# A change to a kernel

A Trainium2 kernel in raw Bass. Each change is traced through the code before it is run; then its result is given, and at the end why.

## The inputs

From the reference program:

~~~python
D_MODEL = 1024
BATCH = 1
SEQ = 256
DEPTH = 2
F32 = jnp.float32
PLE_DIM = 256
EPS = 1e-6
NEG = -1e30
TINY = 1e-30
SSD_W = D_MODEL
SSD_HEAD_DIM = 64
SSD_H = SSD_W // SSD_HEAD_DIM
SSD_G = 2
SSD_HG = SSD_H // SSD_G
SSD_N = 128
SSD_CONV = 5
SSD_XBC = SSD_W + 2 * SSD_G * SSD_N
SSD_CHUNK = 64
HG_W = D_MODEL
HG_HEAD_DIM = 128
HG_H = HG_W // HG_HEAD_DIM
HG_CHUNK = 16
ML_W = D_MODEL
ML_HEAD_DIM = 128
ML_H = ML_W // ML_HEAD_DIM
ML_CHUNK = 64
N_BRANCH = 3
D_FF = 2816
FFN_CONV = 3
IN_SIZES = (SSD_W, SSD_XBC, 2 * SSD_H,
            HG_W, 2 * HG_W, HG_W, HG_W,
            ML_W, ML_W, ML_W, 2 * ML_H, 2 * ML_H, ML_W,
            N_BRANCH * D_MODEL)
N_IN = sum(IN_SIZES)
DEPTH_2 = 1
MIX_WIDTH = D_MODEL
ATTN_WIDTH = MIX_WIDTH // 2
POOL_WIDTH = MIX_WIDTH - ATTN_WIDTH
N_DIFF_HEADS = 4
DIFF_HEAD_DIM = ATTN_WIDTH // (2 * N_DIFF_HEADS)
DIFF_VALUE_DIM = 2 * DIFF_HEAD_DIM
ROT_DIM = DIFF_HEAD_DIM // 4
ROPE_THETA = 500000.0
Q_BLOCK = 128
TOP_K_IN_GROUP = 2
def setup_inputs(seed=0):
    out = dict(first_inputs(seed))
    for name, value in second_inputs(seed + 1).items():
        if name != "x":
            out[name + "_2"] = value
    return out
def setup_inputs(seed=0):
    import zlib
    import numpy as np
    out = dict(_drawn_inputs(seed))
    spreads = {}
    factors = {'ssd_d': 6.849,
     'ssd_norm_g': 3.826,
     'hg_lb_raw': 5.278,
     'hg_norm_g': 6.539,
     'ml_i_bias': 8.0,
     'ml_norm_g': 7.413,
     'norm_ffn_g': 2.998,
     'ffn_conv_b': 3.005,
     'norm1_g_2': 8.0,
     'lambda_q1_2': 8.0,
     'lambda_k1_2': 8.0,
     'lambda_q2_2': 3.501,
     'lambda_k2_2': 8.0,
     'subln_g_2': 8.0,
     'pool_scale_2': 4.29,
     'norm2_g_2': 6.824,
     'b_router_group_2': 8.0,
     'b_router_expert_2': 8.0,
     'final_g_2': 2.957}
    for name, (base, spread) in spreads.items():
        noise = np.random.default_rng([zlib.crc32(name.encode()), seed]).standard_normal(out[name].shape)
        drawn = base * np.exp(spread * noise) if base else spread * noise
        out[name] = jnp.asarray(drawn.astype(out[name].dtype))
    for name, factor in factors.items():
        out[name] = (out[name] * factor).astype(out[name].dtype)
    return out
~~~

## The kernel

This version passes the check below. Parts that the changes do not touch are left out, as marked.

~~~python
from contextlib import ExitStack
import numpy as np
import concourse.bass as bass
from concourse import mybir
F32 = mybir.dt.float32
U32 = mybir.dt.uint32
F32R = mybir.dt.float32r
I32 = mybir.dt.int32
ONE_BITS = 0x3F800000
ALU = mybir.AluOpType
ACT = mybir.ActivationFunctionType
AX_X = mybir.AxisListType.X
P = 128
D = 1024
S = 256
KC = D // P
T = S // P
DEPTH = 2
# ... lines 19 to 27 left out
UC = 2 * P
UNIT = KC * UC
RING = 3
ERING = 6
GBANKS = 3
KINDS = (["rows"] + ["z"] * 4 + ["xbc"] * 6 + ["hf"] * 8 + ["hq"] * 4 + ["hi"] * 4 + ["hg"] * 4
# ... lines 34 to 52 stand in the diff
EARLY = [n for n, kind in enumerate(KINDS) if kind in ("z", "xbc", "hf", "hq", "hi", "hg")]
SPLIT = EARLY + [n for n, kind in enumerate(KINDS) if kind in ("up", "down")]
SPLITS = len(SPLIT)
NTH_SPLIT = {n: i for i, n in enumerate(SPLIT)}
assert UNITS % RING == 0 and USES % GBANKS == 0
USES_PER_BANK = USES // GBANKS
PAR = {}
_at = 0
for _name, _n in (("mix_g", 8), ("conv_w", 60), ("conv_b", 12), ("ssd_d", 8), ("ssd_g", 8), ("hg_g", 8),
                  ("ml_g", 8), ("ffn_g", 8), ("fconv_w", 132), ("fconv_b", 44), ("row_b", 1), ("a_log", 1),
                  ("lb_raw", 32), ("lb_mask", 2), ("p", 512)):
    PAR[_name] = _at
    _at += _n
NPAR = _at
# ... lines 67 to 73 stand in the diff
HEADS2, HD2 = 4, 64
GROUPS, PER_GROUP = 4, 8
# ... lines 76 to 82 stand in the diff
PAR2 = {}
_at = 0
for _name, _n in (("c", 8), ("b_ada", 48), ("fin1_g", 8), ("n1_g", 8), ("n2_g", 8), ("fin2_g", 8), ("sub_g", 1),
                  ("pool_s", 4), ("lam", 4), ("w_pool", 512), ("b_route", 36)):
    PAR2[_name] = _at
    _at += _n
NPAR2 = _at
# ... lines 90 to 96 stand in the diff
WIN_ORDER = (6, 7, 0, 1, 2, 3, 4, 5)
# ... lines 98 to 102 left out
def constants2():
# ... lines 104 to 109 left out
    cos, sin = np.cos(ang).astype(np.float32), np.sin(ang).astype(np.float32)
    ct, sn, rot = np.ones((P, S), np.float32), np.zeros((P, S), np.float32), np.zeros((P, P), np.float32)
# ... lines 112 to 119 left out
    for g in range(4):
        w = 2 << g
        left, right = w // 2, w - 1 - w // 2
# ... lines 123 to 129 stand in the diff
    i = np.arange(P)
# ... lines 131 to 140 left out
    put("mb", np.concatenate([zero, np.where(s >= t, 0, NEG).astype(np.float32)], 1))
# ... lines 142 to 147 stand in the diff
        self.sem, self.per, self.credit = sem, per_layer, credit
    def at(self, lay, n):
        return lay * self.per + (self.credit + n)
class Steps:
    def __init__(self, eng, sem):
        self.eng, self.sem, self.n = eng, sem, 0
    def done(self, ins):
        ins.then_inc(self.sem, 1)
        self.n += 1
    def wait(self, back=0):
        self.eng.wait_ge(self.sem, self.n - back)
def program(nc, stream, par_d, con_d, x_d, par2_d, con2_d, out, upto=None):
    ctx = ExitStack()
    with ctx:
# ... lines 162 to 165 left out
        with nc.sbuf_tensor("ring", [P, RING, UNIT], F32) as ring, nc.sbuf_tensor("arena", [P, 130, S], F32) as arena:
            pass
        ring_r = sb("ring_r", [P, RING, UNIT], F32R)
        as_r, at = {}, 0
# ... lines 170 to 174 left out
        with nc.sbuf_tensor("u", [P, KC, S], F32) as u:
# ... lines 176 to 179 left out
        rows = sb("rows", [96, S])
# ... lines 181 to 191 left out
        mod = sb("mod", [P, 80])
# ... lines 193 to 195 left out
        lb = sb("lb", [P, 3, 16])
# ... lines 197 to 203 left out
        def flat(at, n):
            return arena[:, at:at + n, :].rearrange("p c s -> p (c s)")
# ... lines 206 to 218 left out
        Q2, K2, V2, U2, V2T, O2, P2 = 0, 4, 8, 12, 16, 20, 24
# ... lines 220 to 225 stand in the diff
        banks = [ctx.enter_context(nc.psum_tensor(f"bank{i}", [P, 512], F32)) for i in range(8)]
        G, A = banks[:GBANKS], banks[GBANKS:]
# ... lines 228 to 236 left out
        def high(n):
            i = NTH_SPLIT[n]
            return flat_r((WHI1[i % 3] if i < len(EARLY) else WHI[(i - len(EARLY)) % 3]), KC)
        def half(x, m, which):
            return x.rearrange("p (n two m) -> p n two m", two=2, m=m)[:, :, which, :]
        def cn(name, a, b):
            return con[:, CON[name] + a:CON[name] + b]
        def pc(name, i=0):
            return par[:, PAR[name] + i:PAR[name] + i + 1]
        def c2(name, a, b):
            at = CON2[name]
            return flat(CON2_AT, 7)[:, at + a:at + b]
        def p2(name, i=0, n=1):
            at = PAR2[name]
            return flat(PAR2_AT, 3)[:, at + i:at + i + n]
        def signal(name, per_layer, credit=0):
            return Signal(sem(name), per_layer, credit)
        landed = [sem(f"weights_landed{i}") for i in range(RING)]
# ... lines 255 to 257 left out
        unit_done = signal("unit_done", UNITS)
        freed = [signal(f"bank{i}_read", USES_PER_BANK) for i in range(GBANKS)]
# ... lines 260 to 263 left out
        u_ready = signal("u_ready", 16)
# ... lines 265 to 329 left out
        whi_ok = signal("weights_high_ready", SPLITS)
        wlo_ok = signal("weights_low_ready", SPLITS)
# ... lines 332 to 338 left out
        par2_in = sem("par2_landed")
        cs_ok = sem("silu_c_ready")
        ada_cp, ada_mm = sem("modulation_rows_copied"), sem("modulation_columns_ready")
# ... lines 342 to 361 left out
        def done2(m):
            return unit_done.sem, B2 + m + 1
        def landed2(m):
            return landed[m % RING], 16 * ((B2 + m) // RING + 1)
        def e_slot(m):
            n = m % ERING
            if n < ERING - RING:
# ... lines 369 to 386 stand in the diff
                sched.append((f"rows{n // 3}", 0))
# ... lines 388 to 408 left out
        for i in range(24):
            if i >= 4:
                sched.append(("products", mq + i))
# ... lines 412 to 423 stand in the diff
        sched += [("ho", 1), ("products", gh), ("hnorm", 0), ("products", gh + 1), ("mvt", 0),
# ... lines 425 to 435 left out
        sched += [("products", bh), ("products", bh + 1), ("products", bh + 2), ("mlnorm", 0), ("read", bh),
                  ("mlturn", 0), ("products", bh + 3), ("read", bh + 1), ("read", bh + 2), ("read", bh + 3)]
# ... lines 438 to 444 stand in the diff
# ... lines 445 to 454 left out
        SECOND = ("ada", "attn", "dense")
        second = not upto or upto in SECOND
        n_layers = DEPTH if second else 1
# ... lines 458 to 465 stand in the diff
# ... lines 466 to 474 left out
        def _(sp):
# ... lines 476 to 486 left out
            if second:
# ... lines 488 to 492 left out
                with sp.Fori(1, EXPERTS) as i:
                    for r in range(ERING):
                        sp.wait_ge(unit_done.sem, i * ERING + (B2 + MOE + r - ERING + 1))
                        sp.dma_start(e_slot(r), stream[i * ERING + (B2 + MOE + r)]).then_inc(e_landed[r], 16)
            if not upto or upto == "dense":
                sp.wait_ge(y2_fin, 2)
                sp.dma_start(out, flat(0, KC)).then_inc(stored, 16)
# ... lines 500 to 505 stand in the diff
# ... lines 506 to 519 left out
                for k in range(ML_H):
                    if k >= 4:
                        pool.wait_ge(marg.sem, marg.at(lay, k - 3))
# ... lines 523 to 529 stand in the diff
        def _(pe):
# ... lines 531 to 533 left out
            def unit(lay, n):
                kind = KINDS[n]
                sub = (n - OF["down"]) % 3 if kind == "down" else 0
# ... lines 537 to 547 stand in the diff
# ... lines 548 to 564 left out
                if kind == "rows":
                    for k in range(KC):
                        pe.wait_ge(u_ready.sem, u_ready.at(lay, k + 1))
# ... lines 568 to 574 stand in the diff
                        if not late:
                            pe.wait_ge(freed[use % GBANKS].sem, freed[use % GBANKS].at(lay, use // GBANKS))
                        for part, (xx, wx) in enumerate(((uhi, whi), (ulo, whi), (uhi, wlo))):
                            if part == 2 and i == 0:
                                pe.wait_ge(wlo_ok.sem, wlo_ok.at(lay, NTH_SPLIT[n] + 1))
                            for k in range(4):
                                mm = pe.matmul(G[use % GBANKS][:, :], xx[:, 4 * late + k, i * P:(i + 1) * P], wx[:, k, :],
                                               start=(not late and part == k == 0), stop=(late == 1 and part == 2 and k == 3),
# ... lines 583 to 589 stand in the diff
# ... lines 590 to 609 left out
                else:
                    for c in range(2):
                        for k in range(KC):
# ... lines 613 to 618 stand in the diff
# ... lines 619 to 621 left out
# ... lines 622 to 627 stand in the diff
# ... lines 628 to 764 left out
            def norm2(n):
                for c in range(KC):
                    if c % 2 == 0:
                        pe.wait_ge(sq_ready.sem, sq_ready.at(DEPTH, 4 * (n - 1) + c // 2 + 1))
                    mm = pe.matmul(A[4][:, 0:S], ones, arena[:, SQ + c, :], start=(c == 0), stop=(c == KC - 1))
                mm.then_inc(ss_ready.sem, 1)
            def gemm2(m, x):
# ... lines 772 to 779 left out
                mm.then_inc(unit_done.sem, 1)
            pe.wait_ge(con_in, 16)
            for lay in range(n_layers):
                for kind, k in sched:
# ... lines 784 to 819 stand in the diff
# ... lines 820 to 822 left out
                    for g in (2 * n, 2 * n + 1):
# ... lines 824 to 829 stand in the diff
# ... lines 830 to 833 left out
# ... lines 834 to 844 stand in the diff
# ... lines 845 to 853 left out
            def values(hd):
# ... lines 855 to 866 left out
# ... lines 867 to 875 stand in the diff
# ... lines 876 to 1032 left out
            def moe_units(first, e_gate, e_down, start):
                six, rest = first
# ... lines 1035 to 1041 stand in the diff
                    at = rest + n
# ... lines 1043 to 1076 left out
        def _(act):
            st = Steps(act, act_step)
            def unit(lay, n):
                kind, j = KINDS[n], n - OF[KINDS[n]]
# ... lines 1081 to 1087 stand in the diff
                        act.activation(hvtok[:, i, j // 2 * 512:j // 2 * 512 + 512], G[use % GBANKS][:, :], ACT.Copy)\
                            .then_inc(freed[use % GBANKS].sem, 1)
# ... lines 1090 to 1119 left out
            def rstd_of(src, log, outp, n, ready):
# ... lines 1121 to 1131 stand in the diff
                        if k == 1:
                            act.wait_ge(*evac(lay, OF["out"] + j))
# ... lines 1134 to 1139 left out
                    act.wait_ge(ss_ready.sem, ss_ready.at(lay, k + 1))
# ... lines 1141 to 1146 stand in the diff
                                       ACT.Copy).then_inc(uhi_ok.sem, 1)
# ... lines 1148 to 1212 left out
                elif kind == "mlnorm":
                    act.wait_ge(mcen.sem, mcen.at(lay, 1))
                    act.activation(flat(SQ, KC), flat(HSUM, KC), ACT.Square).then_inc(msq.sem, 1)
                    act.wait_ge(mvar.sem, mvar.at(lay, 1))
# ... lines 1217 to 1226 stand in the diff
                        .then_inc(hhi_ok.sem, 1)
                elif kind == "hid":
                    act.wait_ge(*evac(lay, OF["up"] + k))
                    act.activation(arena[:, FT[k % 2], :], arena[:, FT[k % 2], :], ACT.Silu).then_inc(silu_ok.sem, 1)
            def norm2(n):
                x = h[:].rearrange("p c s -> p (c s)")
                for j in range(4):
                    if n == 1:
# ... lines 1235 to 1270 stand in the diff
                    for c in range(2):
# ... lines 1272 to 1274 left out
                                       accum_out=small[:, 16 + n:17 + n]).then_inc(sc_exp, 1)
# ... lines 1276 to 1281 stand in the diff
                st.done(act.activation(flat(O2 + 2 * n, 2), G[n][:, :], ACT.Copy))
# ... lines 1283 to 1351 left out
        def _(dve):
# ... lines 1353 to 1372 left out
            def unit(lay, n):
# ... lines 1374 to 1383 left out
                if kind == "up":
# ... lines 1385 to 1391 stand in the diff
                    o = h[:, 2 * j:2 * j + 2, :].rearrange("p c s -> p (c s)")
                    tt(o, bank[:, :], o, ALU.add).then_inc(f.sem, 1)
                elif kind == "bs":
                    dve.wait_ge(*evac(lay, n - 1))
# ... lines 1396 to 1416 left out
            def item(kind, k, lay):
                if kind in ("unit", "read"):
                    unit(lay, k)
                elif kind == "norm":
# ... lines 1421 to 1424 left out
                    for c in range(KC):
                        stt(u[:, c, :], x[:, c, :], pc(("mix_g", "ffn_g")[k], c), rstd[:, 1, 0, :], ALU.mult, ALU.mult)\
                            .then_inc(u_ready.sem, 1)
                    for j in range(4):
                        dve.wait_ge(uhi_ok.sem, uhi_ok.at(lay, 4 * k + j + 1))
                        x = u[:, 2 * j:2 * j + 2, :].rearrange("p c s -> p (c s)")
# ... lines 1431 to 1436 stand in the diff
                    st.wait()
                    st.done(tt(small[:, 16:32], raw[0], small[:, 0:16], ALU.subtract))
                    st.wait()
                    tt(small[:, 32:48], raw[1], small[:, 0:16], ALU.subtract).then_inc(lb_in.sem, 1)
# ... lines 1441 to 1452 left out
                    st.done(ts(lb[:, 1, :], lb[:, 0, :], -1.0, 1.0, ALU.mult, ALU.add))
# ... lines 1454 to 1460 stand in the diff
# ... lines 1461 to 1677 left out
                elif kind == "mlturn":
# ... lines 1679 to 1685 left out
# ... lines 1686 to 1693 stand in the diff
                    tt(flat_r(HID + k, 1), x, flat_r(HIDHI + k, 1).bitcast(F32), ALU.subtract).then_inc(hlo_ok.sem, 1)
# ... lines 1695 to 1705 left out
            def norm2(n, scale, shift):
                dve.wait_ge(rs_ready.sem, rs_ready.at(DEPTH, n))
                if shift is None:
                    for c in range(KC):
                        ins = stt(h[:, c, :] if n == 1 else arena[:, c, :], (chunks(PLG, KC) if n == 1 else h)[:, c, :], p2(scale, c), rstd[:, 1, 0, :],
                                  ALU.mult, ALU.mult)
                    ins.then_inc(*((u_ready.sem, 1) if n == 1 else (y2_fin, 1)))
                    return
                st.done(tt(u[:], h[:], rstd[:, 1, 0:1, :].broadcast_to([P, KC, S]), ALU.mult))
                st.wait()
                for c in range(KC):
                    ins = ts(u[:, c, :], u[:, c, :], mod[:, scale + c:scale + c + 1], mod[:, shift + c:shift + c + 1],
                             ALU.mult, ALU.add)
                ins.then_inc(u_ready.sem, 1)
            V.memset(eps[:], EPS).then_inc(eps_set, 1)
            dve.wait_ge(con_in, 16)
            for lay in range(n_layers):
                for kind, k in sched:
# ... lines 1724 to 1747 stand in the diff
                b, before = use2(q_unit(j))
                dve.wait_ge(freed[b].sem, before + 1)
# ... lines 1750 to 1777 left out
            for q in range(4):
# ... lines 1779 to 1781 left out
                sin, cos = (c2(n, 0, S).rearrange("p (c s) -> p c s", c=1).broadcast_to([P, 2, S]) for n in ("sin", "cos"))
                st.done(tt(t, A[q][:, :].rearrange("p (c s) -> p c s", c=2), sin, ALU.mult))
# ... lines 1784 to 1789 stand in the diff
# ... lines 1790 to 1818 left out
            def turned(hd):
# ... lines 1820 to 1822 left out
# ... lines 1823 to 1833 stand in the diff
            ins.then_inc(o2_fin, 1)
            for m in range(WOUT2, ROUTER):
                b, before = use2(m)
                dve.wait_ge(*done2(m))
# ... lines 1838 to 1923 left out
            def dense():
# ... lines 1925 to 1936 left out
                dve.wait_ge(*done2(UNITS2 - 1))
            def hidden(e, parity):
                for j in range(4):
                    dve.wait_ge(gate_ok, e * 4 + (j + 1))
# ... lines 1941 to 1947 stand in the diff
# ... lines 1948 to 1994 left out
def units(w):
    n = w.shape[1]
    return w.reshape(KC, P, n // UC, UC).transpose(2, 1, 0, 3).reshape(n // UC, P, UNIT)
def units_by_token(w):
# ... lines 1999 to 2005 stand in the diff
    for name, n in sizes:
        seg[name] = i["w_in"][lay][:, at:at + n]
        at += n
    rows = np.zeros((D, UC), np.float32)
    rows[:, 0:32], rows[:, 32:48], rows[:, 64:80] = seg["dt"], seg["mi"], seg["mf"]
    g = seg["gates"]
    parts = [units(rows)] + [(units_by_token if k == "hi" else units)(seg[k])
                             for k in ("z", "xbc", "hf", "hq", "hi", "hg", "mq", "mk", "mv", "mo")]
    parts.append(np.stack([units(g[:, :D]), units(i["w_br_ssd"][lay])], 1).reshape(8, P, UNIT))
    parts += [units(w) for w in (g[:, D:2 * D], g[:, 2 * D:], i["w_br_hg"][lay], i["w_br_ml"][lay], i["w_out"][lay])]
    parts.append(units(i["w_up"][lay].reshape(D, 2, FC, P).transpose(0, 2, 1, 3).reshape(D, FC * UC)))
    down = np.zeros((3 * D, D), np.float32)
    down[:FF] = i["w_down"][lay]
# ... lines 2019 to 2025 stand in the diff
# ... lines 2026 to 2046 left out
def second_units(i):
    router = np.zeros((D, UC), np.float32)
    router[:, 0:GROUPS] = i["w_router_group_2"][0]
    router[:, GROUPS:GROUPS + EXPERTS] = i["w_router_expert_2"][0]
    gate_up = np.concatenate([i["w_gate_2"][0], i["w_up_2"][0]], 2)
    gate_up = gate_up.reshape(EXPERTS, 4, 2, P, D).transpose(0, 1, 3, 2, 4).reshape(EXPERTS, 4, P, UNIT)
# ... lines 2053 to 2059 stand in the diff
    def put(name, a):
# ... lines 2061 to 2071 left out
def kernel(**inputs):
    import concourse.bacc as _bacc
    from concourse.bass_utils import run_bass_kernel_spmd as _run
# ... lines 2075 to 2081 stand in the diff
        "par2_d": second_parameters(i),
# ... lines 2083 to 2090 left out
~~~

## The check

Each version is built for the chip and then run in the instruction-level simulator with its race detector on. The run must end, and the outputs must be finite and agree with the reference within bounds. A version can fail by a data race, a semaphore race, a deadlock, NaN or inf, wrong values, a read of memory that it has not written, or a refusal by the build. The simulator fills memory that was never written with NaN and refuses most reads of bytes that still belong to an earlier tile.

## Change 1, to the kernel above

~~~diff
--- before.py
+++ after.py
@@ -34,19 +34,37 @@
          + ["mq"] * 4 + ["mk"] * 4 + ["mv"] * 4 + ["mo"] * 4
          + ["gs", "bs"] * 4 + ["gh"] * 4 + ["gm"] * 4 + ["bh"] * 4 + ["bm"] * 4
          + ["out"] * 4 + ["up"] * 22 + ["down"] * 12 + ["ple"] + ["pleg"] * 4)
+OF = {k: KINDS.index(k) for k in dict.fromkeys(KINDS)}
+PAIRS1 = 3
+ADA1 = len(KINDS)
+KINDS = KINDS + ["ada"] * (2 * PAIRS1)
 UNITS = len(KINDS)
-OF = {k: KINDS.index(k) for k in dict.fromkeys(KINDS)}
+AFTER = {None: 0, OF["mk"] + 1: 1, OF["out"] + 3: 2}
+def unit_order():
+    out = [ADA1, ADA1 + 1]
+    for n in range(ADA1):
+        out.append(n)
+        if n in AFTER:
+            out += [ADA1 + 2 * AFTER[n], ADA1 + 2 * AFTER[n] + 1]
+    return out
+ORDER = unit_order()
+POS = {n: at for at, n in enumerate(ORDER)}
 def bank_uses():
-    use, out = 0, []
-    for n, kind in enumerate(KINDS):
+    use, out = 0, {}
+    for n in ORDER:
+        kind = KINDS[n]
         if kind == "ple":
-            out.append(None)
+            out[n] = None
         elif kind == "down":
-            out.append(use)
+            out[n] = use
             if (n - OF["down"]) % 3 == 2:
                 use += 1
+        elif kind == "ada":
+            out[n] = use
+            if (n - ADA1) % 2:
+                use += 1
         else:
-            out.append(use)
+            out[n] = use
             use += 1
     return out, use
 USE, USES = bank_uses()
@@ -67,7 +85,7 @@
 CON = {}
 _at = 0
 for _name, _n in (("ident", 128), ("ones", 128), ("fw", 512), ("bw", 512), ("mf", 256), ("mb", 256),
-                  ("lev", 896)):
+                  ("lev", 896), ("quarters", 1)):
     CON[_name] = _at
     _at += _n
 NCON = _at
@@ -76,7 +94,11 @@
 EXPERTS = GROUPS * PER_GROUP
 LAMBDA_INIT = 0.8 - 0.6
 ADA_UNITS = 6 * D // UC
-WIN2, WOUT2, ROUTER = ADA_UNITS, ADA_UNITS + 8, ADA_UNITS + 12
+PAIRS2 = ADA_UNITS // 2 - DEPTH * PAIRS1
+ADA_FIRST = 6
+WIN2 = ADA_FIRST
+WOUT2 = WIN2 + 8 + 2 * PAIRS2 - ADA_FIRST
+ROUTER = WOUT2 + 4
 MOE = ROUTER + 1
 UNITS2 = MOE + EXPERTS * 6
 ALL_UNITS = DEPTH * UNITS + UNITS2
@@ -90,7 +112,7 @@
 SLOTS = 64
 CON2 = {}
 _at = 0
-for _name, _n in (("cos", 256), ("sin", 256), ("rot", 128), ("cnt", 1024), ("iota", SLOTS), ("quarters", 1)):
+for _name, _n in (("cos", 256), ("sin", 256), ("rot", 128), ("cnt", 1024), ("iota", SLOTS)):
     CON2[_name] = _at
     _at += _n
 NCON2 = _at
@@ -123,7 +145,6 @@
         cnt = (np.clip(t + right + 1, 0, S) - np.clip(t - left, 0, S)).astype(np.float32)
         c[:, 640 + g * S:640 + (g + 1) * S] = np.float32(1.0) / cnt
     c[:, CON2["iota"]:CON2["iota"] + SLOTS] = np.arange(SLOTS, dtype=np.float32)
-    c[::32, CON2["quarters"]] = 1.0
     return c
 def constants():
     c = np.zeros((P, NCON), np.float32)
@@ -142,6 +163,7 @@
     lev = [((s // (2 * m) == t // (2 * m)) & (s // m != t // m)).astype(np.float32)
            for m in (1, 2, 4, 8, 16, 32, 64)]
     put("lev", np.concatenate(lev, 1))
+    c[::32, CON["quarters"]] = 1.0
     return c
 class Signal:
     def __init__(self, sem, per_layer, credit=0):
@@ -220,6 +242,7 @@
         PADA, PADB, EA, WA, WAT, RD = 28, 33, (38, 42), (46, 48), (50, 52), 54
         HIDE, SG2, WB = (8, 12), 16, 20
         MEMBER, ADA = RD + 3, (60, 62)
+        ADA_L = (40, 122, 30)
         UTOK, PICK, WS, PICKW, XE, SGE, HSE, HTE, YE, WNOW = 0, 8, 24, 58, 98, 106, 108, 110, 112, (56, 57)
         MORE_SLOTS = 74
         CON2_AT, PAR2_AT = 114, 121
@@ -369,18 +392,24 @@
                 return flat(MORE_SLOTS + 8 * n, 8)
             return ring[:, (B2 + MOE + n) % RING, :]
         def use2(m):
-            k = m - WIN2
-            return k % GBANKS, DEPTH * USES_PER_BANK + k // GBANKS
+            if m < WOUT2:
+                k = m - WIN2
+                return k % GBANKS, UB2 + 1 + k // GBANKS
+            return ((2, 5), (0, 4), (1, 5), (2, 6))[m - WOUT2][0], UB2 + ((2, 5), (0, 4), (1, 5), (2, 6))[m - WOUT2][1]
+        UB2 = DEPTH * USES_PER_BANK
+        PAIR_BANK = ((0, UB2), (1, UB2), (2, UB2), (2, UB2 + 3), (1, UB2 + 4), (2, UB2 + 4))
+        def pair2(n):
+            return 2 * n if 2 * n < ADA_FIRST else 2 * n + 8
         def q_unit(j):
             return WIN2 + WIN_ORDER.index(j)
-        G2 = DEPTH * USES_PER_BANK + 12 // GBANKS
+        G2 = (UB2 + 5, UB2 + 6, UB2 + 7)
         def evac(lay, unit):
             k = USE[unit]
             s = freed[k % GBANKS]
             return s.sem, s.at(lay, k // GBANKS + 1)
         def last(kind):
             return OF[kind] + KINDS.count(kind) - 1
-        sched = [("norm", 0), ("split", 1), ("unit", 0), ("lb", 0), ("split", 2), ("rows", 0)]
+        sched = [("ada", 0), ("norm", 0), ("split", 1), ("unit", 0), ("ada_cols", 0), ("lb", 0), ("split", 2), ("rows", 0)]
         for n in range(1, OF["hf"]):
             sched += [("split", n + 2), ("unit", n)]
             if n in (3, 6, 9):
@@ -412,12 +441,18 @@
             k = i - HG_DELAY
             if 0 <= k < HSTEPS:
                 sched.append(("hgA", k))
+            if k == 1:
+                sched.append(("ada", 1))
             if 0 <= k - 1 < HSTEPS:
                 sched.append(("hgB", k - 1))
             if 0 <= k - 2 < HSTEPS:
                 sched.append(("hgC", k - 2))
             if i >= 4:
                 sched.append(("read", mq + i))
+            if k == 1:
+                sched.append(("ada_read", 1))
+            if k == 2:
+                sched.append(("ada_cols", 1))
             if k - 2 == 8:
                 sched.append(("ho", 0))
         gh = OF["gh"]
@@ -438,7 +473,7 @@
         sched += [("unit", OF["bm"] + i) for i in range(4)]
         up = OF["up"]
         sched += [("unit", OF["out"] + i) for i in range(3)]
-        sched += [("split", up), ("unit", OF["out"] + 3), ("split", up + 1), ("norm", 1)]
+        sched += [("split", up), ("unit", OF["out"] + 3), ("split", up + 1), ("ada", 2), ("norm", 1), ("ada_cols", 2)]
         for i in range(24):
             if i < 22:
                 sched += [("split", up + i + 2), ("unit", up + i)]
@@ -458,8 +493,10 @@
         if upto and not second:
             cut = [i for i, s in enumerate(sched) if s[0] == upto][-1]
             sched = sched[:cut + 1]
-        n_units = max([n for k, n in sched if k in ("unit", "products")]) + 1
-        assert upto and not second or [n for k, n in sched if k in ("unit", "products")] == list(range(UNITS))
+        in_order = [m for k, n in sched for m in
+                    ([n] if k in ("unit", "products") else [ADA1 + 2 * n, ADA1 + 2 * n + 1] if k == "ada" else [])]
+        n_units = len(in_order)
+        assert in_order == ORDER[:n_units] and (upto and not second or n_units == UNITS)
         utok = flat(UTOK, 8).rearrange("p (i n) -> p i n", i=T)
         pick = flat(PICK, 16).rearrange("p (i e s) -> p i e s", i=T, e=EXPERTS)
         pickw = flat(PICKW, 16).rearrange("p (i e s) -> p i e s", i=T, e=EXPERTS)
@@ -500,6 +537,7 @@
                 sp.wait_ge(stored, 16)
         @block.gpsimd
         def _(pool):
+            pool.dma_start(mod[:, 64:72], par2_d[:, PAR2["c"]:PAR2["c"] + 8]).then_inc(par2_in, 16)
             for lay in range(n_layers):
                 if lay:
                     pool.wait_ge(h_new.sem, h_new.at(lay, 0))
@@ -523,7 +561,7 @@
                     pool.dma_start(flat(MSPREAD[k % 4], 2), rows_d[SSD_H + k:SSD_H + k + 1].broadcast_to([P, 2 * S]))\
                         .then_inc(bc_in[k % 4], 16)
             if second:
-                pool.wait_ge(unit_done.sem, unit_done.at(DEPTH - 1, last("down") + 1))
+                pool.wait_ge(unit_done.sem, unit_done.at(DEPTH - 1, POS[last("down")] + 1))
                 pool.dma_start(flat(CON2_AT, 7)[:, 0:NCON2], con2_d).then_inc(par2_in, 16)
                 pool.dma_start(flat(PAR2_AT, 3)[:, 0:NPAR2], par2_d).then_inc(par2_in, 16)
         @block.tensor
@@ -537,11 +575,11 @@
                 if n in NTH_SPLIT:
                     pe.wait_ge(whi_ok.sem, whi_ok.at(lay, NTH_SPLIT[n] + 1))
                 else:
-                    pe.wait_ge(landed[n % RING], 16 * (lay * (UNITS // RING) + n // RING + 1))
+                    pe.wait_ge(landed[POS[n] % RING], 16 * (lay * (UNITS // RING) + POS[n] // RING + 1))
                 if n == OF[kind] and kind in NEED:
                     need, count = NEED[kind]
                     pe.wait_ge(need.sem, need.at(lay, count))
-                slot = ring[:, n % RING, :]
+                slot = ring[:, POS[n] % RING, :]
                 if kind == "ple":
                     pe.wait_ge(ym_fin.sem, ym_fin.at(lay, 1))
                     w = slot.rearrange("p (k m) -> p k m", k=2)
@@ -568,7 +606,7 @@
                         mm = pe.matmul(bank[0:96, 0:S], w[:, k, 0:96], u[:, k, :], start=(k == 0), stop=(k == KC - 1))
                 elif kind == "hi":
                     late = (n - OF["hi"]) % 2
-                    whi, wlo = (x.rearrange("p (k m) -> p k m", k=4) for x in (high(n), ring_r[:, n % RING, :]))
+                    whi, wlo = (x.rearrange("p (k m) -> p k m", k=4) for x in (high(n), ring_r[:, POS[n] % RING, :]))
                     uhi, ulo = chunks_r(UHI, KC), chunks_r(ULO1, KC)
                     for i in range(T):
                         use = USE[n - late + i]
@@ -583,7 +621,7 @@
                                                skip_group_check=True)
                 elif n in NTH_SPLIT:
                     ks = min(KC, FC - KC * sub) if kind == "down" else KC
-                    whi, wlo = (x.rearrange("p (k m) -> p k m", k=KC) for x in (high(n), ring_r[:, n % RING, :]))
+                    whi, wlo = (x.rearrange("p (k m) -> p k m", k=KC) for x in (high(n), ring_r[:, POS[n] % RING, :]))
                     if kind == "up":
                         xhi, xlo = chunks_r(UHI, KC), u_r
                     elif kind == "down":
@@ -613,6 +651,19 @@
                             mm = pe.matmul(bank[:, c * S:(c + 1) * S], w[:, k, c * P:(c + 1) * P], x[:, k, :],
                                            start=(k == 0), stop=(k == KC - 1))
                 mm.then_inc(unit_done.sem, 1)
+            def ada_products(w, m, b):
+                for k in range(2):
+                    for g in range(4):
+                        mm = pe.matmul(G[b][32 * g:32 * g + 32, m * UC:(m + 1) * UC],
+                                       mod[:, 64 + 2 * g + k:65 + 2 * g + k].broadcast_to([P, 32]), w[:, 2 * g + k, :],
+                                       start=(k == 0), stop=(k == 1))
+                mm.then_inc(unit_done.sem, 1)
+            def ada_columns(n, b, at):
+                pe.wait_ge(ada_cp, n + 1)
+                for c in range(4):
+                    mm = pe.matmul(G[b][:, c:c + 1], flat(at, 2)[:, c * P:(c + 1) * P], cn("quarters", 0, 1),
+                                   start=True, stop=True)
+                mm.then_inc(ada_mm, 1)
             def turn(src, done, lay, wait):
                 for q in range(4):
                     for c in range(4):
@@ -622,6 +673,18 @@
             def item(kind, k, lay):
                 if kind in ("unit", "products"):
                     unit(lay, k)
+                elif kind == "ada":
+                    if k == 0:
+                        pe.wait_ge(cs_ok, 1)
+                    use = USE[ADA1 + 2 * k]
+                    if lay or use >= GBANKS:
+                        pe.wait_ge(freed[use % GBANKS].sem, freed[use % GBANKS].at(lay, use // GBANKS))
+                    for m in range(2):
+                        at = POS[ADA1 + 2 * k + m]
+                        pe.wait_ge(landed[at % RING], 16 * (lay * (UNITS // RING) + at // RING + 1))
+                        ada_products(ring[:, at % RING, :].rearrange("p (k m) -> p k m", k=KC), m, use % GBANKS)
+                elif kind == "ada_cols":
+                    ada_columns(lay * PAIRS1 + k, USE[ADA1 + 2 * k] % GBANKS, ADA_L[k])
                 elif kind == "norm":
                     for c in range(KC):
                         if c % 2 == 0:
@@ -784,36 +847,29 @@
                     item(kind, k, lay)
             if not second:
                 return
+            def ada_pair(n):
+                b, before = PAIR_BANK[n]
+                pe.wait_ge(freed[b].sem, before)
+                for m in range(2):
+                    pe.wait_ge(*landed2(pair2(n) + m))
+                    ada_products(ring[:, (pair2(n) + m) % RING, :].rearrange("p (k m) -> p k m", k=KC), m, b)
+            def ada_cols2(n):
+                ada_columns(DEPTH * PAIRS1 + n, PAIR_BANK[n][0], ADA[n % 2])
+            ada_pair(0)
             norm2(1)
-            def modulation_columns(n):
-                pe.wait_ge(ada_cp, n + 1)
-                for c in range(4):
-                    mm = pe.matmul(A[2][:, 4 * n + c:4 * n + c + 1], flat(ADA[n % 2], 2)[:, c * P:(c + 1) * P],
-                                   c2("quarters", 0, 1), start=True, stop=True)
-                return mm
-            pe.wait_ge(cs_ok, 1)
-            for m in range(ADA_UNITS):
-                if m == 4:
-                    norm2(2)
-                if m % 2 == 0 and m >= 4:
-                    modulation_columns(m // 2 - 2).then_inc(ada_mm, 1)
-                pe.wait_ge(*landed2(m))
-                w = ring[:, m % RING, :].rearrange("p (k m) -> p k m", k=KC)
-                for k in range(2):
-                    for g in range(4):
-                        mm = pe.matmul(G[m // 2 % 2][32 * g:32 * g + 32, m % 2 * UC:(m % 2 + 1) * UC],
-                                       mod[:, 64 + 2 * g + k:65 + 2 * g + k].broadcast_to([P, 32]), w[:, 2 * g + k, :],
-                                       start=(k == 0), stop=(k == 1))
-                mm.then_inc(unit_done.sem, 1)
-            for n in (ADA_UNITS // 2 - 2, ADA_UNITS // 2 - 1):
-                modulation_columns(n).then_inc(ada_mm, 1)
             pe.wait_ge(lam_in, 1)
             pe.matmul(A[3][:, 0:2], con[0:64, CON["ones"]:CON["ones"] + P], small[0:64, 0:2], start=True, stop=True)\
                 .then_inc(lam_mm, 1)
+            ada_pair(1)
+            ada_cols2(0)
+            ada_pair(2)
+            ada_cols2(1)
+            norm2(2)
+            ada_cols2(2)
             if upto == "ada":
                 return
             pe.wait_ge(u_ready.sem, u_ready.at(DEPTH, 2))
-            for m in range(WIN2, WOUT2):
+            for m in range(WIN2, WIN2 + 8):
                 gemm2(m, u)
                 if m in (WIN2 + 5, WIN2 + 6):
                     n = m - WIN2 - 5
@@ -824,6 +880,7 @@
                         mm = pe.matmul(A[4][:, g % 2 * S:g % 2 * S + S], p2("w_pool", g * P, P), arena[:, RD + g, :],
                                        start=True, stop=True)
                     mm.then_inc(pool_mm, 1)
+            ada_pair(3)
             for q in range(4):
                 b, before = use2(q_unit(q))
                 pe.wait_ge(freed[b].sem, before + 1)
@@ -834,11 +891,13 @@
             for q in range(2):
                 b, before = use2(q_unit(4 + q))
                 pe.wait_ge(freed[b].sem, before + 1)
+            ada_cols2(3)
             pe.wait_ge(rope_ok, 2)
             for i in range(T):
                 for c in range(4):
                     mm = pe.transpose(A[i][:, c * P:(c + 1) * P], arena[:, V2 + c, i * P:(i + 1) * P], ident)
                 mm.then_inc(v2T, 1)
+            ada_pair(4)
             def scores(hd):
                 if hd < 2:
                     pe.wait_ge(rope_ok, 4)
@@ -867,9 +926,13 @@
                 mm.then_inc(o2_ok, 1)
             scores(0)
             scores(1)
+            ada_cols2(4)
+            ada_pair(5)
             for hd in range(HEADS2):
                 if hd == 0:
                     pe.wait_ge(pool_fin, 2)
+                elif hd == 1:
+                    ada_cols2(5)
                 values(hd)
                 if hd + 2 < HEADS2:
                     scores(hd + 2)
@@ -1035,7 +1098,7 @@
                 n = 0
                 if e_gate is not None:
                     for j in range(3):
-                        pe.wait_ge(freed[j].sem, e_gate + G2)
+                        pe.wait_ge(freed[j].sem, e_gate + G2[j])
                     if not isinstance(e_gate, int) or e_gate:
                         pe.wait_ge(e4_freed, e_gate)
                 for j in range(4) if e_gate is not None else ():
@@ -1081,7 +1144,7 @@
                 j = j // 2 if kind in ("gs", "bs") else j
                 if kind in ("bs", "bh", "bm", "out", "down") or kind == "hi" and j % 2 == 0:
                     return
-                act.wait_ge(unit_done.sem, unit_done.at(lay, n + 1))
+                act.wait_ge(unit_done.sem, unit_done.at(lay, POS[n] + 1))
                 if kind == "hi":
                     for i in range(T):
                         use = USE[n - 1 + i]
@@ -1121,11 +1184,19 @@
                 st.done(act.activation(log, src, ACT.Ln, scale=1.0 / n, bias=eps[:, 0:1]))
                 st.wait()
                 act.activation(outp, log, ACT.Exp, scale=-0.5).then_inc(ready.sem, 1)
+            def ada_read(n, b, done, at):
+                act.wait_ge(*done)
+                act.activation(flat(at, 2), G[b][:, :], ACT.Copy).then_inc(ada_cp, 1)
             def keep_h(lay):
                 act.activation(h[:].rearrange("p c s -> p (c s)"), flat(PLG, KC), ACT.Copy)
+            def ada_item(k, lay):
+                n = ADA1 + 2 * k + 1
+                ada_read(lay * PAIRS1 + k, USE[n] % GBANKS, (unit_done.sem, unit_done.at(lay, POS[n] + 1)), ADA_L[k])
             def item(kind, k, lay):
                 if kind in ("unit", "read"):
                     unit(lay, k)
+                elif kind == "ada_read":
+                    ada_item(k, lay)
                 elif kind == "norm":
                     for j in range(4):
                         x = h[:, 2 * j:2 * j + 2, :].rearrange("p c s -> p (c s)")
@@ -1141,6 +1212,7 @@
                     rstd_of(A[4][:, 0:S], rstd[:, 0, 0, :], rstd[:, 1, 0, :], D, rs_ready)
                     if lay and k == 0:
                         keep_h(lay)
+                    ada_item(2 * k, lay)
                     for j in range(4):
                         act.wait_ge(u_ready.sem, u_ready.at(lay, KC * k + 2 * j + 2))
                         act.activation(flat_r(UHI + 2 * j, 2), u[:, 2 * j:2 * j + 2, :].rearrange("p c s -> p (c s)"),
@@ -1217,10 +1289,10 @@
                     rstd_of(small[:, 16:32], small[:, 32:48], small[:, 48:64], P, mrs)
                 elif kind == "split":
                     i = NTH_SPLIT[k]
-                    act.wait_ge(landed[k % RING], 16 * (lay * (UNITS // RING) + k // RING + 1))
+                    act.wait_ge(landed[POS[k] % RING], 16 * (lay * (UNITS // RING) + POS[k] // RING + 1))
                     if i >= 3 and SPLIT[i - 3] == k - 3:
-                        act.wait_ge(unit_done.sem, unit_done.at(lay, k - 2))
-                    act.activation(high(k), ring[:, k % RING, :], ACT.Copy).then_inc(whi_ok.sem, 1)
+                        act.wait_ge(unit_done.sem, unit_done.at(lay, POS[k - 3] + 1))
+                    act.activation(high(k), ring[:, POS[k] % RING, :], ACT.Copy).then_inc(whi_ok.sem, 1)
                 elif kind == "hsplit":
                     act.wait_ge(hid_ok.sem, hid_ok.at(lay, k + 1))
                     act.activation(flat_r(HIDHI + k, 1), arena[:, HID + k, :], ACT.Copy)\
@@ -1235,36 +1307,39 @@
                         act.wait_ge(h_new.sem, h_new.at(DEPTH - 1, j + 1))
                         x = flat(PLG, KC)
                     elif n == 3:
-                        act.wait_ge(freed[(WOUT2 - WIN2 + j) % GBANKS].sem, use2(WOUT2 + j)[1] + 1)
+                        act.wait_ge(freed[use2(WOUT2 + j)[0]].sem, use2(WOUT2 + j)[1] + 1)
                     act.activation(flat(SQ + 2 * j, 2), x[:, j * 512:(j + 1) * 512], ACT.Square).then_inc(sq_ready.sem, 1)
                 act.wait_ge(ss_ready.sem, ss_ready.at(DEPTH, n))
                 rstd_of(A[4][:, 0:S], rstd[:, 0, 0, :], rstd[:, 1, 0, :], D, rs_ready)
             act.dma_start(h[:].rearrange("p c s -> p (c s)"), x_d).then_inc(x_in, 16)
             act.wait_ge(eps_set, 1)
+            act.wait_ge(par2_in, 16)
+            act.activation(mod[:, 64:72], mod[:, 64:72], ACT.Silu).then_inc(cs_ok, 1)
             for lay in range(n_layers):
                 for kind, k in sched:
                     item(kind, k, lay)
             if not second:
                 return
+            def ada_read2(n):
+                if n >= 2:
+                    act.wait_ge(ada_mm, DEPTH * PAIRS1 + n - 1)
+                ada_read(DEPTH * PAIRS1 + n, PAIR_BANK[n][0], done2(pair2(n) + 1), ADA[n % 2])
             norm2(1)
-            act.wait_ge(par2_in, 32)
-            act.activation(mod[:, 64:72], p2("c", 0, 8), ACT.Silu).then_inc(cs_ok, 1)
-            for n in range(ADA_UNITS // 2):
-                if n == 1:
-                    act.wait_ge(u_ready.sem, u_ready.at(DEPTH, 1))
-                    norm2(2)
-                act.wait_ge(*done2(2 * n + 1))
-                if n >= 2:
-                    act.wait_ge(ada_mm, n - 1)
-                act.activation(flat(ADA[n % 2], 2), G[n % 2][:, :], ACT.Copy).then_inc(ada_cp, 1)
+            ada_read2(0)
+            ada_read2(1)
             act.wait_ge(lam_mm, 1)
             act.activation(small[:, 2:4], A[3][:, 0:2], ACT.Exp).then_inc(lam_exp, 1)
+            act.wait_ge(u_ready.sem, u_ready.at(DEPTH, 1))
+            norm2(2)
+            ada_read2(2)
             if upto == "ada":
                 return
-            for m in range(WIN2, WOUT2):
+            for m in range(WIN2, WIN2 + 8):
                 act.wait_ge(*done2(m))
                 b, before = use2(m)
                 act.activation(flat(Q2 + 2 * WIN_ORDER[m - WIN2], 2), G[b][:, :], ACT.Copy).then_inc(freed[b].sem, 1)
+            ada_read2(3)
+            ada_read2(4)
             def exps(hd):
                 act.wait_ge(sc_max, hd + 1)
                 for i in range(T):
@@ -1276,6 +1351,8 @@
             for hd in range(HEADS2):
                 if hd >= 2:
                     act.wait_ge(w2_ok, hd - 1)
+                if hd == 2:
+                    ada_read2(5)
                 exps(hd)
             for n in range(2):
                 act.wait_ge(o2_ok, 2 * n + 2)
@@ -1385,7 +1462,7 @@
                     dve.wait_ge(center.sem, center.at(lay, 6 + j + 1))
                     taps(lay, n, FFN_CONV, "fconv_w", (j, j + FC), (FT[j % 2], FT[j % 2] + 1))
                     return
-                dve.wait_ge(unit_done.sem, unit_done.at(lay, n + 1))
+                dve.wait_ge(unit_done.sem, unit_done.at(lay, POS[n] + 1))
                 bank, f = G[USE[n] % GBANKS], freed[USE[n] % GBANKS]
                 if kind in ("out", "down"):
                     j = j // 3 if kind == "down" else j
@@ -1431,6 +1508,10 @@
                         low = u_r[:, 2 * j:2 * j + 2, :].rearrange("p c s -> p (c s)") if k else flat_r(ULO1 + 2 * j, 2)
                         ins = tt(low, x, flat_r(UHI + 2 * j, 2).bitcast(F32), ALU.subtract)
                     ins.then_inc(ulo_ok.sem, 1)
+                elif kind == "ada_cols":
+                    n, b = lay * PAIRS1 + k, USE[ADA1 + 2 * k] % GBANKS
+                    dve.wait_ge(ada_mm, n + 1)
+                    V.tensor_copy(mod[:, 4 * n:4 * n + 4], G[b][:, 0:4]).then_inc(freed[b].sem, 1)
                 elif kind == "lb":
                     raw = [par[:, PAR["lb_raw"] + 16 * i:PAR["lb_raw"] + 16 * i + 16] for i in range(DEPTH)]
                     st.done(tt(small[:, 0:16], raw[0], raw[1], ALU.max))
@@ -1454,7 +1535,7 @@
                     dve.wait_ge(nega_exp.sem, nega_exp.at(lay, 1))
                     st.done(ts(nega[:, 1:2], nega[:, 0:1], -1.0, None, ALU.mult))
                 elif kind == "rows":
-                    dve.wait_ge(*evac(lay, 0))
+                    dve.wait_ge(*evac(lay, OF["rows"]))
                     stt(rtmp[:, 0, :], rows[:, :], -1.0, rows[:, :], ALU.mult, ALU.max).then_inc(sp_abs.sem, 1)
                     dve.wait_ge(sp_ln.sem, sp_ln.at(lay, 1))
                     st.done(stt(dtr[:, :], rows[0:32, :], 0.0, rtmp[0:32, 0, :], ALU.max, ALU.add))
@@ -1686,8 +1767,8 @@
                     ins.then_inc(ym_fin.sem, 1)
                 elif kind == "split":
                     dve.wait_ge(whi_ok.sem, whi_ok.at(lay, NTH_SPLIT[k] + 1))
-                    w = ring[:, k % RING, :]
-                    tt(ring_r[:, k % RING, :], w, high(k).bitcast(F32), ALU.subtract).then_inc(wlo_ok.sem, 1)
+                    w = ring[:, POS[k] % RING, :]
+                    tt(ring_r[:, POS[k] % RING, :], w, high(k).bitcast(F32), ALU.subtract).then_inc(wlo_ok.sem, 1)
                 elif kind == "hsplit":
                     dve.wait_ge(hhi_ok.sem, hhi_ok.at(lay, k + 1))
                     x = arena[:, HID + k, :]
@@ -1724,24 +1805,30 @@
                     item(kind, k, lay)
             if not second:
                 return
-            dve.wait_ge(par2_in, 32)
-            norm2(1, "fin1_g", None)
+            dve.wait_ge(par2_in, 48)
+            for k in range(PAIRS1):
+                dve.wait_ge(*evac(DEPTH - 1, ADA1 + 2 * k))
+            st.done(tt(mod[:, 0:24], mod[:, 0:24], p2("b_ada", 0, 24), ALU.add))
             st.wait()
+            st.done(stt(mod[:, 48:56], mod[:, 8:16], 1.0, p2("n1_g", 0, 8), ALU.add, ALU.mult))
+            st.done(ts(mod[:, 73:74], p2("sub_g"), 1.0 - LAMBDA_INIT, None, ALU.mult))
             lam = p2("lam", 0, 4)
             st.done(tt(small[0:64, 0:1], lam[0:64, 0:1], lam[0:64, 1:2], ALU.mult))
             tt(small[0:64, 1:2], lam[0:64, 2:3], lam[0:64, 3:4], ALU.mult).then_inc(lam_in, 1)
-            dve.wait_ge(ada_mm, ADA_UNITS // 2)
-            st.done(tt(mod[:, 0:48], A[2][:, 0:48], p2("b_ada", 0, 48), ALU.add))
-            st.wait()
-            st.done(stt(mod[:, 48:56], mod[:, 8:16], 1.0, p2("n1_g", 0, 8), ALU.add, ALU.mult))
-            st.done(stt(mod[:, 56:64], mod[:, 32:40], 1.0, p2("n2_g", 0, 8), ALU.add, ALU.mult))
-            st.done(ts(mod[:, 73:74], p2("sub_g"), 1.0 - LAMBDA_INIT, None, ALU.mult))
+            def ada_keep2(n):
+                b, at = PAIR_BANK[n][0], DEPTH * PAIRS1 * 4 + 4 * n
+                dve.wait_ge(ada_mm, DEPTH * PAIRS1 + n + 1)
+                tt(mod[:, at:at + 4], G[b][:, 0:4], p2("b_ada", at, 4), ALU.add).then_inc(freed[b].sem, 1)
+            norm2(1, "fin1_g", None)
             dve.wait_ge(lam_exp, 1)
             st.done(tt(small[:, 4:5], small[:, 3:4], small[:, 2:3], ALU.subtract))
             st.wait()
             st.done(ts(mod[:, 72:73], small[:, 4:5], -LAMBDA_INIT, None, ALU.add))
             st.wait()
+            ada_keep2(0)
+            ada_keep2(1)
             norm2(2, 48, 0)
+            ada_keep2(2)
             if upto == "ada":
                 return
             for j in (6, 7):
@@ -1784,6 +1871,7 @@
                 st.done(tt(x, x, cos, ALU.mult))
                 st.wait()
                 tt(x, x, t, ALU.add).then_inc(rope_ok, 1)
+            ada_keep2(3)
             for i in range(T):
                 dve.wait_ge(v2T, i + 1)
                 V.tensor_copy(v2tok[:, i, :], A[i][:, :]).then_inc(v2T_cp, 1)
@@ -1823,11 +1911,17 @@
                 V.tensor_copy(flat(WAT[hd % 2], 2), A[4][:, :]).then_inc(w2T_cp, 1)
             maxima(0)
             maxima(1)
+            ada_keep2(4)
             for hd in range(HEADS2):
                 weights(hd)
                 turned(hd)
                 if hd + 2 < HEADS2:
                     maxima(hd + 2)
+                if hd == 0:
+                    ada_keep2(5)
+            for n in (3, 4, 5):
+                dve.wait_ge(freed[PAIR_BANK[n][0]].sem, PAIR_BANK[n][1] + 1)
+            st.done(stt(mod[:, 56:64], mod[:, 32:40], 1.0, p2("n2_g", 0, 8), ALU.add, ALU.mult))
             dve.wait_ge(o2_rs, 1)
             for hd in range(HEADS2):
                 ins = stt(arena[:, O2 + hd, :], arena[:, O2 + hd, :], mod[:, 73:74], arena[:, RD + hd, :], ALU.mult, ALU.mult)
@@ -1941,7 +2035,7 @@
                     o = arena[:, HIDE[parity] + j, :]
                     if j < 3:
                         tt(o, arena[:, SG2 + j, :], E4[j][:, S:2 * S], ALU.mult).then_inc(freed[j].sem, 1)
-                        dve.wait_ge(freed[j].sem, e + (G2 + 1))
+                        dve.wait_ge(freed[j].sem, e + (G2[j] + 1))
                     else:
                         tt(o, arena[:, SG2 + j, :], E4[j][:, S:2 * S], ALU.mult).then_inc(e4_freed, 1)
                         dve.wait_ge(e4_freed, e + 1)
@@ -1999,7 +2093,7 @@
     return w.reshape(2, 4, P, 2, 512).transpose(3, 0, 2, 1, 4).reshape(4, P, UNIT)
 def by_channel(v):
     return v.reshape(-1, P).T
-def layer_units(i, lay):
+def layer_units(i, lay, ada):
     sizes = (("z", D), ("xbc", 1536), ("dt", 32), ("hq", D), ("hf", 2 * D), ("hi", D), ("hg", D), ("mq", D), ("mk", D),
              ("mv", D), ("mi", 16), ("mf", 16), ("mo", D), ("gates", 3 * D))
     seg, at = {}, 0
@@ -2019,7 +2113,8 @@
     parts.append(down.reshape(3, KC, P, 4, UC).transpose(3, 0, 2, 1, 4).reshape(12, P, UNIT))
     parts.append(i["w_ple"][lay].reshape(2, P, D).transpose(1, 0, 2).reshape(1, P, UNIT))
     parts.append(units(i["w_ple_gate"][lay]))
-    return np.concatenate(parts)
+    parts.append(ada[2 * PAIRS1 * lay:2 * PAIRS1 * (lay + 1)])
+    return np.concatenate(parts)[ORDER]
 def layer_parameters(i, lay):
     par = np.zeros((P, NPAR), np.float32)
     def put(name, a):
@@ -2053,7 +2148,9 @@
     down = i["w_down_2"][0].reshape(EXPERTS, 2, 2, P, D).transpose(0, 1, 3, 2, 4).reshape(EXPERTS, 2, P, UNIT)
     experts = np.concatenate([gate_up, down], 1)
     order = moe_order()
-    return np.concatenate([units(i["w_ada_2"][0]), units(i["w_in_2"][0])[list(WIN_ORDER)], units(i["w_out_2"][0]), units(router),
+    ada = units(i["w_ada_2"][0])[DEPTH * 2 * PAIRS1:]
+    return np.concatenate([ada[:ADA_FIRST], units(i["w_in_2"][0])[list(WIN_ORDER)], ada[ADA_FIRST:],
+                           units(i["w_out_2"][0]), units(router),
                            experts[[e for e, _ in order], [j for _, j in order]]])
 def second_parameters(i):
     par = np.zeros((P, NPAR2), np.float32)
@@ -2075,7 +2172,7 @@
     i = {k: np.asarray(v) for k, v in inputs.items()}
     x = i["x"][0].T.reshape(KC, P, S).transpose(1, 0, 2).reshape(P, KC * S)
     arrays = {
-        "stream": np.concatenate([layer_units(i, 0), layer_units(i, 1), second_units(i)]),
+        "stream": np.concatenate([layer_units(i, lay, units(i["w_ada_2"][0])) for lay in range(DEPTH)] + [second_units(i)]),
         "par_d": np.stack([layer_parameters(i, lay) for lay in range(DEPTH)]),
         "con_d": constants(),
         "x_d": np.ascontiguousarray(x),
~~~

### Trace

1. Hunks in order.
 - KINDS gains six "ada" units, with ORDER, POS and USE following the new order. CON gains "quarters" and CON2 loses it. The second phase gets new WIN2, WOUT2 and ROUTER.
 - ADA_L = (40, 122, 30) is added to the arena. use2, PAIR_BANK and G2 recount the `freed` semaphores. sched gets ada, ada_read and ada_cols items.
 - The pool DMAs c into `mod[:, 64:72]`, and its last-down wait uses POS.
 - PE gets ada_products and ada_columns in the G banks, both in the layers and in the second phase.
 - ACT gets SiLU at the start, ada_read, and POS in its waits. DVE gets ada_cols, ada_keep2, POS and reordered lam and b_ada work.
 - The host side reorders the stream.

2. Counts. The old KINDS has 114 entries, so ADA1=114 and UNITS=120, with 120 % 3 = 0. Uses were 114-1-12+4=105 and are now 108, so 36 per bank, and the assertion holds. POS is n+2 up to n=36, n+4 for 37..74 and n+6 from 75. Pair 1 stands at 39,40 and pair 2 at 79,80. B2=240, WOUT2=6+8+12-6=20, ROUTER=24, MOE=25. Earlier B2+MOE was 228+37=265; now it is 240+25=265, so expert slots keep their phase.

3. Stream. Layers take ada[0:6] and ada[6:12]. The second phase takes ada[12:18], eight w_in units, ada[18:24], w_out and router. Pair n always fills mod columns 4n..4n+3, and pair2 gives 0,2,4,14,16,18. Indices agree.

4. Do the splits deadlock against the inserted pairs? Around norm 1 the order is split 75 (position 81), unit 74 (78), split 76 (82), ada 2 (79,80). A three-slot ring gives position 81 after 78 is done. PE reaches it without any ACT split. Position 82 needs 79, which is PE's first ada unit. That unit needs its bank freed from the use three back, out+1, which DVE read before split 75. ACT and DVE are then released. At the layer start, split 1 is position 3 and needs position 0, ada 0, which PE runs first. ada 0 needs its landed weights, `cs_ok`, posted before ACT's loop, and in layer 1 freed[0] >= 36, the whole of layer 0. No cycle.

5. Pair 0 bank: use 0 in layer 0. ACT reads it after rstd in norm 0 (`ada_item(2 * k, lay)` gives 0 and 2), PE rewrites columns 0..3 after `ada_cp`, and DVE copies and increments `freed[0]`. The next use, 3, waits for 1. In layer 1 ada 0 waits freed[0] >= 36, the whole of layer 0.

6. Pair 1: n=36 has use 37, so the pair has use 38, bank 2. It follows mq+5, which places k=1 at i=5. HG_DELAY is in a left-out line; the ORDER assertion checks it. ACT copies at the end of i=5, PE sums and DVE frees at i=6, and use 41 (mq+8, i=8) is the first to need it. Use 40 needs mq+5, read at i=5. No cycle.

7. Ordering of c: the pool's first DMA brings `par2_in` to 16, ACT waits 16, then writes SiLU and posts `cs_ok`. The other two loads come after layer 1's last down unit, so only the first can satisfy 16. DVE waits 48, the full count. PE reads the second tables after `u_ready.at(DEPTH, 2)`, posted by DVE after that wait.

8. Second-phase banks, relative to UB2=72. Pairs 0,1,2 take banks 0,1,2 at 0, leaving 1,1,1. The w_in units k=0..7 take (0,1),(1,1),(2,1),(0,2),(1,2),(2,2),(0,3),(1,3), leaving 4,4,3. Pair 3 is (2,3), pair 4 (1,4), pair 5 (2,4), leaving 4,5,5. w_out is (2,5),(0,4),(1,5),(2,6), leaving 5,6,7, which is G2. Could the router index past that tuple? The old G2 counted 12 uses, 8+4, so the router took no G bank.

9. Does the second phase hang? PE runs pair 0, norm2(1), lam, pair 1, cols 0, pair 2, cols 1, norm2(2), cols 2. ACT does read 0 and read 1 with no column wait, then exp, norm2(2), and read 2 with `ada_mm` >= 7, posted by cols 0. DVE's keep 0 and keep 1 need 7 and 8, both ahead of PE's norm2(2). In attention, ACT's read 5 needs w2_ok >= 1 and unit 19. DVE posts w2_ok in weights(0), and PE runs pair 5 before values(0) with freed[2] >= 76 from keep 3. PE's cols 5 waits for read 5, and DVE's keep 5 follows maxima(2), whose scores(2) PE issues before cols 5. It drains.

10. Buffer reuse. Read n overwrites ADA[n%2] after ada_mm >= 6+n-1, which is exactly cols n-2. Attention outputs lie in G[0] and G[1] (`G[n][:, :]` copied to O2). Pair 5 uses bank 2, while pair 4's bank 1 is freed by keep 4 before weights(0), ahead of values(2). No collision appears.

11. PSUM flags: each group has start at k=0 and adds at k=1. The four g groups sit in separate 32-partition quadrants, and the m halves run one after another. The Trainium skill's PSUM page says `first_mm` clears bits, not data, over bank times quadrant, so the finished half keeps its data. Column sums are single matmuls, so their clears hurt nothing.

12. DVE reads its own mod columns. Before adding b_ada it waits evac for all three layer-1 pairs, and the same banks held the layer-0 pairs at lower counts. Then `st.wait()` precedes 48:56, and a later st.wait precedes norm2(2). Before 56:64 it waits freed for pairs 3, 4, 5; bank 2's 76 implies pair 2's 73. Each read is covered.

13. Arena: does ADA_L at 40, 122 or 30 overlap live data? UHI, PLG, SQ and the mLSTM places are in left-out lines. ACT writes 40 while DVE may read PLG in layer 1's norm 0, and read 1 at 62 no longer waits for u_ready. The printed lines show no overlap. 122 lies inside PAR2_AT, loaded only after layer 1's last down unit. Hidden waits on raw unit numbers cannot be checked either.

14. Constants: "quarters" is last in CON, so other offsets stay. `c[::32]` puts ones at partitions 0, 32, 64, 96, matching the four g groups. c2 shrinks to 1728 of 1792 columns.

15. Forecast: ring positions, bank counts and waits all close. The riskiest new access is ACT's copy into ADA_L[0] and ADA[1] beside DVE's norm reads; no printed line shows them overlapping. The riskiest bank, pair 5 in bank 2, closes on `pe.wait_ge(freed[b].sem, before)` with keep 3's increment. A pass is expected, with the unseen arena layout as the residual doubt.

Verdict before the run: it passes the check (chance of passing: 77 in 100).

### Result

The version passed the check. It also gave the right result on a Trainium2 chip.

## Why change 1 passed

A near version read memory that it had not written, or went out of bounds:

~~~text
RuntimeError: Attempt to read data for sbuf tensor arena (id: 7) accessed memory that's potentially conflicting with
  - weights_and_u_split (line 185, 
~~~

From that version to this one:

~~~diff
--- before.py
+++ after.py
@@ -395,13 +395,13 @@
             if m < WOUT2:
                 k = m - WIN2
-                return k % GBANKS, U2 + 1 + k // GBANKS
-            return ((2, 5), (0, 4), (1, 5), (2, 6))[m - WOUT2][0], U2 + ((2, 5), (0, 4), (1, 5), (2, 6))[m - WOUT2][1]
-        U2 = DEPTH * USES_PER_BANK
-        PAIR_BANK = ((0, U2), (1, U2), (2, U2), (2, U2 + 3), (1, U2 + 4), (2, U2 + 4))
+                return k % GBANKS, UB2 + 1 + k // GBANKS
+            return ((2, 5), (0, 4), (1, 5), (2, 6))[m - WOUT2][0], UB2 + ((2, 5), (0, 4), (1, 5), (2, 6))[m - WOUT2][1]
+        UB2 = DEPTH * USES_PER_BANK
+        PAIR_BANK = ((0, UB2), (1, UB2), (2, UB2), (2, UB2 + 3), (1, UB2 + 4), (2, UB2 + 4))
         def pair2(n):
             return 2 * n if 2 * n < ADA_FIRST else 2 * n + 8
         def q_unit(j):
             return WIN2 + WIN_ORDER.index(j)
-        G2 = (U2 + 5, U2 + 6, U2 + 7)
+        G2 = (UB2 + 5, UB2 + 6, UB2 + 7)
         def evac(lay, unit):
             k = USE[unit]
~~~

The easiest break is a Python name. The kernel already binds `Q2, K2, V2, U2, V2T, O2, P2 = 0, 4, 8, 12, 16, 20, 24` as arena places. The change needs a base for the `freed` counts, and in the passing version it is `UB2 = DEPTH * USES_PER_BANK`, which leaves `U2` at 12.

The near version wrote `U2 = DEPTH * USES_PER_BANK` in the same `program` scope, after the tuple. With 36 uses per bank, `U2` became 72. The bank counts stayed right, since both spellings give the same values to `use2`, `PAIR_BANK` and `G2`. Any later use of `U2` as an arena index, however, moved from chunk 12 to chunk 72.

The message names a read of `arena` that conflicts with `weights_and_u_split`, which fits bytes last held under another tensor's name. It does not print the reading instruction, and the uses of `U2` as a place are in left-out lines, so the exact pair is likely, not shown. The rename is the only difference between the two versions. The binding rule comes from the code and Python. The refusal comes from the message.

The trace in hindsight. The forecast was right. The pass rests on the ring and bank recounts of steps 2, 4 and 8, which hold: 120 units, 36 uses per bank, final counts 5, 6, 7. None of them checks whether a newly bound name already stood in the scope, which is where the near version failed; steps 8 and 9 would read the same for it. Step 13's doubt about `ADA_L` and the removed `u_ready` wait is settled for this build by the race-checked run; the arena map stays unprinted. Step 6 leaned on the left-out `HG_DELAY` through the order assertion, and step 9 placed the `w2_ok` increment in `weights(0)` without a printed line.

To carry over. When a change adds a short constant inside one long function that names arena places the same way, look for an earlier binding of that name and for closures that still index with it; correct counter arithmetic does not show the collision.
